# A change to a kernel

A Trainium2 kernel in Tile. Each change is traced through the code before it is run; then its result is given, and at the end why.

## The inputs

From the reference program:

~~~python
D_MODEL = 1024
BATCH = 1
SEQ = 128
DEPTH = 1
DEC_BATCH = 1
DEC_SEQ = 2048
PAST_LEN = 128
GRID_W = 64
MIX_WIDTH = D_MODEL
A_WIDTH = MIX_WIDTH // 2
B_WIDTH = MIX_WIDTH - A_WIDTH
HEAD_DIM = 64
A_HEADS = A_WIDTH // HEAD_DIM
DECAY_LORA = 64
ICLR_LORA = 64
IN_WIDTH = 4 * A_WIDTH + 4 * B_WIDTH
IN_SPLITS = tuple(int(s) for s in np.cumsum([A_WIDTH] * 4 + [B_WIDTH] * 3))
NORM_EPS = 1e-6
GN_EPS = 64e-5
kernel_name = "bidir_rwkv7_shortconv_hybrid_dit_step"
_drawn_inputs = setup_inputs
def setup_inputs(seed: int = 0) -> dict:
    key = jax.random.key(seed)
    ks = jax.random.split(key, 32)
    f32 = jnp.float32
    L = DEPTH
    def nrm(k, shape, s):
        return jax.random.normal(k, shape, f32) * s
    return {
        "x_prompt": nrm(ks[0], (BATCH, SEQ, D_MODEL), 1.0),
        "x_sample": nrm(ks[1], (DEC_BATCH, DEC_SEQ, D_MODEL), 1.0),
        "c": nrm(ks[2], (DEC_BATCH, D_MODEL), 1.0),
        "state_wkv": nrm(ks[3], (DEC_BATCH, DEPTH, 2, A_HEADS, HEAD_DIM, HEAD_DIM), 0.5),
        "c_ctx": nrm(ks[4], (D_MODEL,), 1.0),
        "w_ada": nrm(ks[5], (L, D_MODEL, 3 * D_MODEL), 0.5 * D_MODEL ** -0.5),
        "b_ada": nrm(ks[6], (L, 3 * D_MODEL), 0.02),
        "norm_g": 1.0 + nrm(ks[7], (L, D_MODEL), 0.02),
        "w_in": nrm(ks[8], (L, D_MODEL, IN_WIDTH), D_MODEL ** -0.5),
        "shift_mu": jax.random.uniform(ks[9], (L, 3, A_WIDTH), f32),
        "decay_w0": jax.random.uniform(ks[10], (L, 2, A_WIDTH), f32, -4.0, 1.0),
        "decay_down": nrm(ks[11], (L, 2, D_MODEL, DECAY_LORA), D_MODEL ** -0.5),
        "decay_up": nrm(ks[12], (L, 2, DECAY_LORA, A_WIDTH), 0.5 * DECAY_LORA ** -0.5),
        "iclr_bias": nrm(ks[13], (L, 2, A_WIDTH), 0.5),
        "iclr_down": nrm(ks[14], (L, 2, D_MODEL, ICLR_LORA), D_MODEL ** -0.5),
        "iclr_up": nrm(ks[15], (L, 2, ICLR_LORA, A_WIDTH), 0.5 * ICLR_LORA ** -0.5),
        "kk_scale": 0.85 + nrm(ks[16], (L, A_WIDTH), 0.05),
        "ka_scale": 1.0 + nrm(ks[17], (L, A_WIDTH), 0.05),
        "bonus_rk": nrm(ks[18], (L, A_WIDTH), 0.1),
        "gn_w": 1.0 + nrm(ks[19], (L, A_WIDTH), 0.02),
        "gn_b": nrm(ks[20], (L, A_WIDTH), 0.02),
        "conv_w": nrm(ks[21], (L, 3, B_WIDTH), 3.0 ** -0.5),
        "w_out": nrm(ks[22], (L, MIX_WIDTH, D_MODEL), MIX_WIDTH ** -0.5),
        "final_g": 1.0 + nrm(ks[23], (D_MODEL,), 0.02),
    }
def setup_inputs(seed=0):
    import zlib
    import numpy as np
    out = dict(_drawn_inputs(seed))
    spreads = {}
    factors = {'state_wkv': 8.0, 'gn_w': 8.0, 'gn_b': 8.0, 'final_g': 2.904}
    for name, (base, spread) in spreads.items():
        noise = np.random.default_rng([zlib.crc32(name.encode()), seed]).standard_normal(out[name].shape)
        drawn = base * np.exp(spread * noise) if base else spread * noise
        out[name] = __import__('jax').numpy.asarray(drawn.astype(out[name].dtype))
    for name, factor in factors.items():
        out[name] = (out[name] * factor).astype(out[name].dtype)
    return out
~~~

## The kernel

This version passes the check below. Parts that the changes do not touch are left out, as marked.

~~~python
import numpy as np
from contextlib import ExitStack
import concourse.bass as bass
from concourse import mybir
from concourse.masks import make_identity
F32 = mybir.dt.float32
F32R = mybir.dt.float32r
BF16 = mybir.dt.bfloat16
AF = mybir.ActivationFunctionType
ALU = mybir.AluOpType
PSUM = bass.MemoryType.PSUM
DRAM = bass.MemoryType.DRAM
NT = 2176
NCTX = 128
BLK = [(0, 384), (384, 384), (768, 384), (1152, 384), (1536, 384), (1920, 256)]
THIRD = [(0, 1), (2, 3), (4, 5)]
DEC = 0.6065306597126334
V_MU, V_W0, V_IB, V_KK, V_KA, V_RK, V_GW, V_GB, V_CW, V_NG, V_BSH, V_BSC, V_C, V_CC = (
    0, 12, 20, 28, 32, 36, 40, 44, 48, 60, 68, 76, 84, 92)
NV = 100
D_MU1, D_MUH, D_W0H, D_IBH, D_KA2, D_RKQ, D_GWH, D_GBH, D_CWH = 0, 12, 24, 32, 40, 44, 48, 52, 56
ND = 68
class Ctx:
    pass
def place(d, h):
    x = 1 - h if d == 0 else h
    return slice(x * 64, x * 64 + 64)
class Pool:
    def __init__(self, K, name, side, bufs=1, space=None):
        kw = dict(space=space) if space else {}
        self.cm = K.tc.tile_pool(name=name, bufs=bufs, side=side, reuse_waits="tile", **kw)
        self.tile = self.cm.__enter__().tile
    def close(self):
        self.cm.__exit__(None, None, None)
def phase1(K):
    nc, tc, A, S = K.nc, K.tc, K.A, K.S
    V, G, P, T = nc.vector, nc.gpsimd, nc.scalar, nc.tensor
    cp = Pool(K, "p1c", "left")
    wp = Pool(K, "p1w", "left", 2)
    hl = Pool(K, "p1h", "left", 2)
    tp = Pool(K, "p1t", "left")
    ca = Pool(K, "p1ca", "right")
    hr = Pool(K, "p1hr", "right")
    ta_ = Pool(K, "p1ta", "right")
    pmm = Pool(K, "pmm", "left", 5, PSUM)
    pax = Pool(K, "pax", "right", 3, PSUM)
    idt = cp.tile([128, 128], F32, name="idt")
    make_identity(nc, idt)
    vec = cp.tile([128, NV], F32, name="vec")
    nc.sync.dma_start(vec[:], A["vec"])
    ones = tp.tile([128, 128], F32, tag="pv", name="ones", bufs=1)
    nc.sync.dma_start(ones[:], A["cst"][:, 0:128])
    onr = cp.tile([128, 128], F32R, name="onr")
    V.tensor_copy(onr[:], ones[:])
    onf = cp.tile([128, 128], F32R, name="onf")
    V.tensor_scalar(onf[:], ones[:], 0.0, 1.0, ALU.mult, ALU.add)
    smask = ca.tile([128, 384], BF16, name="smask")
    eps = cp.tile([128, 1], F32, name="eps")
    V.memset(eps[:], 1e-6)
    nln2 = cp.tile([128, 1], F32, name="nln2")
    V.memset(nln2[:], -0.6931471805599453)
    dv = cp.tile([128, ND], F32, name="dv")
    def ts(o, i, s1, s2=None, o0=ALU.mult, o1=ALU.add, eng=V):
        if s2 is None:
            eng.tensor_scalar(o, i, s1, None, o0)
        else:
            eng.tensor_scalar(o, i, s1, s2, o0, o1)
# ... lines 68 to 75 left out
    def vcol(i):
        return vec[:, i:i + 1]
    def dcol(i):
        return dv[:, i:i + 1]
    def load_up():
        raw = ta_.tile([128, 2, 2, 512], F32, tag="x", name="upraw", bufs=1)
        for h in range(2):
            nc.sync.dma_start(raw[h * 64:h * 64 + 64], A["wup"].rearrange("n (d p) c -> p n d c", d=2))
        parts = ca.tile([128, 8, 512], F32R, tag="upx", name="ups")
        hi, lo = [parts[:, i:i + 4].rearrange("p (n d) c -> p n d c", d=2) for i in (0, 4)]
        for n in range(2):
            V.tensor_copy(hi[:, n], raw[:, n])
            V.tensor_tensor(lo[:, n], raw[:, n], hi[:, n].bitcast(F32), ALU.subtract)
            for d in range(2):
                up[n, d] = (hi[:, n, d], lo[:, n, d])
    kept = set()
    late = []
    def load_w(cb):
        w = wp.tile([128, 2, 8, 128], F32R, tag="w", name=f"w{cb}_{K.u()}", bufs=4)
        if cb in kept:
            nc.sync.dma_start(w[:].bitcast(F32), S["wsp"][cb])
            return w
        raw = wp.tile([128, 8, 128], F32, tag="wr", name=f"wr{cb}_{K.u()}", bufs=2)
        nc.sync.dma_start(raw[:], A["win"][cb])
        P.copy(w[:, 0], raw[:])
        V.tensor_tensor(w[:, 1], raw[:], w[:, 0].bitcast(F32), ALU.subtract)
        nc.sync.dma_start(S["wsp"][cb], w[:].bitcast(F32))
        kept.add(cb)
        return w
    def run(gen):
        for _ in gen:
            pass
    def make_h(j, x):
        t0, n = BLK[j]
        xt, rt = x
        hh = (hr if j in (0, 3) else hl).tile([128, 2, 8, 384], F32R, tag="h", name=f"h{j}")
        hs[j] = hh
        segs = [(0, 128, 1), (128, n, 0)] if j == 0 else [(0, n, 0)]
        for k in range(8):
# ... lines 115 to 117 left out
            for a, b, s in segs:
                c = slice(a, b)
                V.scalar_tensor_tensor(xt[:, k, c], xt[:, k, c], gs[:, k % 4, s:s + 1], rt[:, c], ALU.mult, ALU.mult)
                P.activation(hh[:, 0, k, c], xt[:, k, c], AF.Identity, bias=sh[:, k % 4, s:s + 1])
                V.scalar_tensor_tensor(hh[:, 1, k, c], xt[:, k, c], sh[:, k % 4, s:s + 1], hh[:, 0, k, c].bitcast(F32), ALU.add, ALU.subtract)
        yield 8
    def dense(w, hh, n, nm):
        ps = pmm.tile([128, 384], F32, tag="mm", name=f"mm{nm}_{K.u()}")
        products(ps, w, hh, n, range(8))
        return ps
    def products(ps, w, hh, n, ks):
        for k in ks:
            T.matmul(ps[:, :n], w[:, 0, k], hh[:, 0, k, :n], start=k == 0, stop=False)
            T.matmul(ps[:, :n], w[:, 0, k], hh[:, 1, k, :n], start=False, stop=False)
            K.dense = T.matmul(ps[:, :n], w[:, 1, k], hh[:, 0, k, :n], start=False, stop=k == 7).ins
    sc = cp.tile([128, 8, 2], F32, name="silu_c")
    th = tp.tile([128, 8, 2], F32, tag="silth", name="silth")
# ... lines 135 to 139 left out
    def load_x(j, pool=ta_, tag="x"):
        t0, n = BLK[j]
        xt = pool.tile([128, 8, 384], F32, tag=tag, name=f"x{j}")
        nc.sync.dma_start(xt[:, :, :n], A["xt"].rearrange("(k p) t -> p k t", p=128)[:, :, t0:t0 + n])
        return xt
    scp = cp.tile([128, 8, 32], F32, name="scp")
    G.memset(scp[:], 0.0)
    V.tensor_copy(scp[:, :, 0:2], sc[:])
    sel = cp.tile([128, 2], F32, name="sel")
    nc.sync.dma_start(sel[:], A["cst"][:, 512:514])
    def mod_rows(ps, wt, ks):
        for i, k in enumerate(ks):
            q = 32 * (k % 4)
            T.matmul(ps[q:q + 32, :], scp[:, k, :], wt[:, i, :], start=k < 4, stop=k >= 4)
    def parts_of(t_, n, nm, eng):
        hi = ta_.tile([128, 384], F32R, tag="hsh", name=f"hsh{nm}", bufs=1)
        lo = ta_.tile([128, 384], F32R, tag="vt", name=f"hsl{nm}", bufs=1)
        P.copy(hi[:, :n], t_[:, :n])
        eng.tensor_tensor(lo[:, :n], t_[:, :n], hi[:, :n].bitcast(F32), ALU.subtract)
        return hi, lo
    def part_sum(o, t_, n, nm, eng=G):
        hi, lo = parts_of(t_, n, nm, eng)
        ps = pax.tile([128, 384], F32, tag="ax", name=f"ps{nm}")
        T.matmul(ps[:, :n], o[:], hi[:, :n], start=True, stop=False)
        T.matmul(ps[:, :n], o[:], lo[:, :n], start=False, stop=True)
        return ps
    def norm(*a):
        run(norm_steps(*a))
        return xb[a[0]]
    def norm_steps(j, xt, eng=G):
        t0, n = BLK[j]
        acc = ta_.tile([128, 384], F32, tag="kk" if j == 1 else "nrm", name=f"ssq{j}", bufs=1)
        P.activation(acc[:, :n], xt[:, 0, :n], AF.Square)
        for k in range(1, 8):
            sq = ta_.tile([128, 384], F32, tag="t", name=f"sqx{j}_{k}", bufs=2)
# ... lines 175 to 178 left out
        ps = part_sum(onf, acc, n, f"q{j}", eng)
# ... lines 180 to 184 left out
    hsl = [hr.tile([128, 8, 512], F32, tag="h", name="wadas0")]
    hsl += [hl.tile([128, 12, 512], F32, tag="h", name=f"wadas{i}") for i in range(1, 3)]
# ... lines 187 to 190 left out
    def first_products(ws, ks):
        n = BLK[0][1]
        if ks[0] == 0:
            psf.extend(pmm.tile([128, 384], F32, tag="mm", name=f"mmf{i}_{K.u()}") for i in range(len(ws)))
        for ps, w in zip(psf[-len(ws):], ws):
            products(ps, w, hs[0], n, ks)
    psm = {}
    for i, b in enumerate((0, 2, 1, 3)):
        pr = pmm.tile([128, 512], F32, tag="mm", name=f"psrow{b}")
        for k2 in range(2):
            wt = hsl[i][:, k2 * 4:k2 * 4 + 4] if i < 3 else hsl[k2 + 1][:, 8:12]
            nc.sync.dma_start(wt, A["wada"][b][:, k2 * 4:k2 * 4 + 4])
            mod_rows(pr, wt, range(k2 * 4, k2 * 4 + 4))
        if i == 0:
# ... lines 205 to 210 left out
        rows = tp.tile([128, 512], F32, tag="pv", name=f"modrow{b}", bufs=1)
        V.tensor_copy(rows[:], pr[:])
        hf = b % 2
        if hf not in psm:
            psm[hf] = pax.tile([128, 8, 2], F32, tag="ax", name=f"psmod{hf}")
        for cb in range(4):
            T.matmul(psm[hf][:, b // 2 * 4 + cb, :], rows[:, cb * 128:(cb + 1) * 128], sel[:], start=True, stop=True)
        if b >= 2:
            gs = cp.tile([128, 4, 2], F32, name=f"gs{hf}")
            sh = cp.tile([128, 4, 2], F32, name=f"sh{hf}")
# ... lines 221 to 236 left out
    NRAW = 2
    rawl = [cp.tile([128, 6, 66], F32, name=f"rawl{i}") for i in range(NRAW)]
    rawc = [cp.tile([128, 130], F32, name=f"rawc{i}") for i in range(1)]
# ... lines 240 to 245 left out
    NPP = 1
    pp = [[ca.tile([128, 6, 65], F32, name=f"pp{d}_{i}") for i in range(NPP)] for d in range(2)]
# ... lines 248 to 250 left out
    carry = cp.tile([128, 2, 3, 64], F32, name="vcarry")
    cnt = dict(raw=0, rawc=0, pp=0)
    def rot(lst, key):
        i = cnt[key]
        cnt[key] = i + 1
        return lst[i % len(lst)]
    def lat_off(j):
        return 128 if j == 0 else 0
    def shifted(ps, j, mi, g, nm, bufs=2):
        t0, n = BLK[j]
        lo = lat_off(j)
        R = (n - lo) // 64
        rp = rot(rawl, "raw")
        P.copy(rp[:, :R, 1:65], ps[:, lo:n].rearrange("p (r c) -> p r c", c=64))
        q1 = tp.tile([128, 384], F32, tag="q1", name=f"q1{nm}_{K.u()}", bufs=2)
        P.activation(q1[:, :n], ps[:, :n], AF.Identity, scale=dcol(D_MU1 + mi * 4 + g))
        s = tp.tile([128, 384], F32, tag="sh", name=f"sh{nm}_{K.u()}", bufs=2)
        G.tensor_tensor(s[:, lo:n].rearrange("p (r c) -> p r c", c=64), rp[:, :R, 0:64], rp[:, :R, 2:66], ALU.add)
        if lo:
            rc = rot(rawc, "rawc")
            P.copy(rc[:, 1:129], ps[:, 0:128])
            V.tensor_tensor(s[:, 0:128], rc[:, 0:128], rc[:, 2:130], ALU.add)
        o = ta_.tile([128, 384], F32, tag="or" if nm == "v" else f"o{nm}", name=f"o{nm}_{K.u()}", bufs=bufs)
        V.scalar_tensor_tensor(o[:, :n], s[:, :n], dcol(D_MUH + mi * 4 + g), q1[:, :n], ALU.mult, ALU.add)
        return o
    def spill(name, g, j, t_, nm):
        t0, n = BLK[j]
        nc.sync.dma_start(S[name][g * 128:(g + 1) * 128, t0:t0 + n], t_[:, :n])
    pcsum = {}
    npair = [0, 0]
    spare = []
    def pair():
        npair[0] += 1
        nm = f"pair{npair[0]}"
        if late and npair[0] % 2:
            return wp.tile([128, 2, 384], F32, tag="wr", name=nm, bufs=2)
        return ta_.tile([128, 2, 384], F32, tag="sp", name=nm, bufs=2)
    def spill2(d, k, g, j, t_):
        t0, n = BLK[j]
        nc.sync.dma_start(S[f"ops{d}"][k:k + 2, g * 128:(g + 1) * 128, t0:t0 + n].rearrange("k p t -> p k t"), t_[:, :, :n])
    def staging(t_):
        npair[1] += 1
        if len(late) == 1:
            return wp.tile([128, 384], F32, tag="wr", name=f"stage{npair[1]}", bufs=2)
        if late:
            k = npair[1] % 8 * 384
            return spare[0][:, k:k + 384]
        return t_
    def triangles(g, j, todo):
        t0, n = BLK[j]
        nch, c0 = n // 64, t0 // 64
        ps = [pax.tile([128, 6, 64], F32, tag="ax", name=f"psA{g}_{j}_{x[0]}") for x in todo]
        for u in range(nch):
            us = slice(u * 64, u * 64 + 64)
            for h in range(2):
                r = slice(h * 64, h * 64 + 64)
                for p_, (d, al, be, _) in zip(ps, todo):
                    x, y = (be, al) if d == 0 else (al, be)
                    T.matmul(p_[place(d, h), u, :], x[r, us], y[r, us], start=True, stop=True)
        for p_, (d, _, _, t_) in zip(ps, todo):
            o = t_[:, :].rearrange("p (k u i) -> p k u i", k=2, i=32)
            P.copy(o[:, :, :nch], p_[:, :nch].rearrange("p u (k i) -> p k u i", k=2))
            for r in (slice(32, 64), slice(96, 128)):
                K.mark = P.copy(o[r, 0, :nch], p_[r, :nch, 32:64]).ins
            nc.sync.dma_start(S["at"][d, g, c0:c0 + nch].rearrange("u s b j i -> (s b j) u i"), o[:, 0, :nch])
            nc.sync.dma_start(S["lo"][d, g * 128:g * 128 + 128, c0:c0 + nch], o[:, 1, :nch])
    def mixA(g, j, ws, hh, lw, pre):
        t0, n = BLK[j]
        nch = n // 64
        c0, pc0 = t0 // 64, BLK[j - j % 2][0] // 64
        if j % 2 == 0:
            pcsum[g] = tp.tile([128, 2, 12], F32, tag="pcs", name=f"pcs{g}_{j}", bufs=2)
        pcs = pcsum[g]
        tl = lambda tag, b=1: (tp if tag == "sg" else ta_).tile([128, 384], F32, tag=tag, name=f"{tag}_{g}_{j}_{K.u()}", bufs=b)
        wk, wr_ = ws
        psk, psr = pre or (None, None)
        kS = shifted(psk or dense(wk, hh, n, "k"), j, 1, g, "k", 1)
        sq = tl("sq")
        P.activation(sq[:, :n], kS[:, :n], AF.Square, scale=vcol(V_KK + g))
        pss = part_sum(onr, sq, n, f"s{g}_{j}")
        n2 = sq
        V.tensor_scalar(n2[:, :n], pss[:, :n], 1e-24, None, ALU.max)
        V.reciprocal(n2[:, :n], n2[:, :n])
        kk = tl("kk")
# ... lines 335 to 337 left out
        rS = shifted(psr or dense(wr_, hh, n, "r"), j, 0, g, "r", 1)
        kds, todo = [], []
        for d in range(2):
            cs = slice(g * 128, g * 128 + 128)
            def lup(which):
                ps = pmm.tile([128, 384], F32, tag="mm", name=f"up{which}_{K.u()}")
                hi, lo = up[which, d]
                x = lw[which * 2 + d]
                T.matmul(ps[:, :n], hi[:, cs], x[:, :n], start=True, stop=False)
                T.matmul(ps[:, :n], lo[:, cs], x[:, :n], start=False, stop=True)
                return ps
            psw = lup(0)
# ... lines 350 to 358 left out
            c3 = c[:, :n].rearrange("p (a b) -> p a b", b=64)
            P.activation(pt[:, :nch, 1 - d:65 - d], c3, AF.Exp)
            P.activation(c[:, :n], c[:, :n], AF.Exp, bias=nln2[:], scale=-1.0)
            psa = lup(1)
# ... lines 363 to 366 left out
            al, rh = ar[:, d], ar[:, 1 - d]
            V.tensor_tensor(v3(al), v3(kk), pt[:, :nch, d:64 + d], ALU.mult)
            V.tensor_tensor(v3(rh), v3(rS), pt[:, :nch, 1 - d:65 - d], ALU.mult)
            spill2(d, 2 * d, g, j, ar)
            G.tensor_copy(pcs[:, d, c0 - pc0:c0 - pc0 + nch], pt[:, :nch, 64 - 64 * d])
            kd = tl("kd", 2)
            P.activation(kd[:, :n], ta[:, :n], AF.Identity, bias=dcol(D_KA2 + g), scale=vcol(V_KA + g))
# ... lines 374 to 379 left out
            spill2(d, 2 - 2 * d, g, j, kb)
            todo.append((d, al, be, staging(ta)))
            if not late or d:
                triangles(g, j, todo)
                todo = []
            kds.append(kd)
        if j % 2:
            nc.sync.dma_start(S["pc"][g * 128:(g + 1) * 128, :, pc0:c0 + nch], pcs[:, :, :c0 + nch - pc0])
        bs = kds[0]
        V.tensor_tensor(bs[:, :n], kds[0][:, :n], kds[1][:, :n], ALU.add)
        V.scalar_tensor_tensor(bs[:, :n], bs[:, :n], dcol(D_RKQ + g), rS[:, :n], ALU.mult, ALU.mult)
        psb = part_sum(onr, bs, n, f"b{g}_{j}")
        bsum = tl("bsum", 2)
        P.copy(bsum[:, :n], psb[:, :n])
        return bsum
    def gateA(g, j, ws, hh, bsum):
        t0, n = BLK[j]
        nch = n // 64
        tl = lambda tag, b=1: (tp if tag == "sg" else ta_).tile([128, 384], F32, tag=tag, name=f"{tag}_{g}_{j}_{K.u()}", bufs=b)
        wv, wg = ws
        vS = shifted(dense(wv, hh, n, "v"), j, 2, g, "v", 1)
        psv = pax.tile([128, 3, 128], F32, tag="ax", name=f"psv{g}_{j}")
        for i in range(n // 128):
            T.transpose(psv[:, i, :], vS[:, i * 128:(i + 1) * 128], idt[:])
        vt = (wp if late else ta_).tile([128, 3, 128], F32, tag="wr" if late else "vt", name=f"vt{g}_{j}", bufs=2 if late else 1)
        c0 = 1 if lat_off(j) else 0
        if c0:
            P.copy(vt[:, 0], psv[:, 0])
        heads = lambda x: x[:, c0:n // 128].rearrange("p i (h c) -> p i h c", h=2)
        m = n // 128 - c0
        mn = ta_.tile([128, 3, 2], F32, tag="vmean", name=f"vmean{g}_{j}", bufs=1)
        V.tensor_reduce(mn[:, :m], heads(psv), mybir.AxisListType.X, ALU.add)
        V.scalar_tensor_tensor(heads(vt), mn[:, :m].unsqueeze(3).broadcast_to((128, m, 2, 64)), -1.0 / 64, heads(psv), ALU.mult, ALU.add)
        for i in range(2):
            nc.sync.dma_start(S["vt"][g, :, t0 // 64 + i:t0 // 64 + nch:2], vt[i * 64:i * 64 + 64, :nch // 2])
        psg = dense(wg, hh, n, "g")
        tg = tl("sg", 2)
# ... lines 417 to 424 left out
    def convB(g, j, ws, hh):
        t0, n = BLK[j]
        lo = lat_off(j)
        R = (n - lo) // 64
# ... lines 429 to 431 left out
        ct = tp.tile([128, 384], F32, tag="q1", name=f"ct{g}_{j}", bufs=2)
        P.copy(ct[:, :n], psc[:, :n])
        psu = dense(wu, hh, n, "u")
        cw = [dcol(D_CWH + i * 4 + g) for i in range(3)]
        def taps(o, prev, mid, nxt):
            ts(o, mid, cw[1])
            if prev is not None:
                V.scalar_tensor_tensor(o, prev, cw[0], o, ALU.mult, ALU.add)
            if nxt is not None:
                V.scalar_tensor_tensor(o, nxt, cw[2], o, ALU.mult, ALU.add)
        o = tp.tile([128, 7, 64], F32, tag="ob", name=f"ob{g}_{j}", bufs=2)
# ... lines 443 to 453 left out
        pv = tp.tile([128, 8, 64], F32, tag="pv", name=f"pv{g}_{j}", bufs=1)
# ... lines 455 to 471 left out
    def gateB(g, j, ws, hh, conv):
        o, oc, back, m = conv
        t0, n = BLK[j]
        lo = lat_off(j)
        R = (n - lo) // 64
# ... lines 477 to 479 left out
        sg = tp.tile([128, 384], F32, tag="sg", name=f"sgb{g}_{j}", bufs=2)
# ... lines 481 to 483 left out
        bsv = tp.tile([128, 7, 64], F32, tag="pv", name=f"bsv{g}_{j}", bufs=1)
        dst = S["mixT"][512 + g * 128:640 + g * 128]
        if lo:
            V.tensor_tensor(oc, oc, sg[:, 0:128], ALU.mult)
            V.tensor_tensor(oc, oc, psb[:, 0:128], ALU.mult)
            nc.sync.dma_start(dst[:, 0:128], oc)
        V.tensor_tensor(bsv[:, 1:1 + R, :], r3(sg[:, lo:n]), r3(psb[:, lo:n]), ALU.mult)
        if g >= 2:
# ... lines 492 to 497 left out
        tok = t0 + lo - 64 * back
        nc.sync.dma_start(dst[:, tok:tok + 64 * m], o[:, :m, :])
    def gate_rows():
        for b in range(2):
            pr = pmm.tile([128, 512], F32, tag="mm", name=f"psgr{b}")
            for k2 in range(4):
                wt = wp.tile([128, 2, 512], F32, tag="wr", name=f"wgate{b}{k2}", bufs=2)
                nc.sync.dma_start(wt[:], A["wada"][4 + b][:, k2 * 2:k2 * 2 + 2])
                mod_rows(pr, wt, (k2 * 2, k2 * 2 + 1))
                yield
            rows = tp.tile([128, 512], F32, tag="pv", name=f"gaterow{b}", bufs=1)
            P.copy(rows[:], pr[:])
            yield
            yield
            pg = pmm.tile([2, 512], F32, tag="mm", name=f"psgate{b}")
            T.matmul(pg[:], sel[:], rows[:], start=True, stop=True)
            gr = tp.tile([2, 512], F32, tag="pv", name=f"gate{b}", bufs=1)
            nc.sync.dma_start(gr[:], A["bgate"][:, b * 512:(b + 1) * 512].broadcast_to((2, 512)))
            V.tensor_tensor(gr[:], pg[:], gr[:], ALU.add)
            nc.sync.dma_start(S["gate"][:, b * 512:(b + 1) * 512], gr[:])
    up = {}
    def lora_down(j, wd, wi, pre):
        n = BLK[j][1]
        nm = j % 2
        lw = [ta_.tile([128, 384], F32R, tag=f"lw{i}_{nm}", name=f"lw{i}_{j}") for i in range(4)]
        for which, (w, fn) in enumerate(((wd, AF.Tanh), (wi, AF.Copy))):
            ps = pre[which] if pre else dense(w, hs[j], n, f"l{which}")
            f = tp.tile([128, 384], F32, tag="q1", name=f"lf{which}_{j}", bufs=2)
            P.activation(f[:, :n], ps[:, :n], fn)
            for d in range(2):
                a, b = slice(d * 64, d * 64 + 64), slice(64 - d * 64, 128 - d * 64)
                t_ = lw[which * 2 + d]
                V.tensor_copy(t_[a, :n], f[a, :n])
                V.tensor_tensor(t_[b, :n], f[a, :n], t_[a, :n].bitcast(F32), ALU.subtract)
        return lw
    def coming(j, j2):
        yield from norm_steps(j, load_x(j))
        yield from make_h(j, xb[j])
        yield from norm_steps(j2, load_x(j2))
    for t3, js in enumerate(THIRD):
        wd, wi = wlora if t3 == 0 else (load_w(32), load_w(33))
        lws, pre, conv, sums = {}, {}, {}, {}
        if t3:
            late.append(t3)
        more = coming(*THIRD[t3 + 1]) if t3 < 2 else iter(())
        WA, WB = ((4, 0), (8, 12)), ((20, 24), (28, 16))
        early = gate_rows() if t3 == 0 else iter(())
        def prepare(j):
            if j not in hs:
                if t3 == 0:
                    pre[0] = psf[2:]
                    mraw = ta_.tile([128, 384], F32, tag="t", name="smaskraw", bufs=2)
                    nc.sync.dma_start(mraw[:], A["cst"][:, 128:512])
                    V.tensor_copy(smask[:], mraw[:])
                run(make_h(j, xb[j]))
            lws[j] = lora_down(j, wd, wi, psf[:2] if j == 0 else None)
# ... lines 554 to 580 left out
        def partB(g, j, h, wb):
            if h == 0:
                conv[g, j] = convB(g, j, wb, hs[j])
            else:
                gateB(g, j, wb, hs[j], conv.pop((g, j)))
# ... lines 586 to 589 left out
        if t3 == 2:
            spare.append(ta_.tile([128, 3072], F32, tag="x", name="stages", bufs=1))
            early = K.ahead1(hr.tile([128, 6144], F32, tag="h", name="inv"))
# ... lines 593 to 607 left out
        for _ in early:
# ... lines 609 to 634 left out
SCR = {}
# ... lines 636 to 638 left out
NST = 17
LA = 3
ROUND = "f b L L S u b S b S S U S T U S L S B S L B B".split()
ROUND_END = "f b L L u S b S b S U S T U S L L S B S B B S".split()
def phase2(K):
    nc, tc, A, S = K.nc, K.tc, K.A, K.S
    V, G, P, T = nc.vector, nc.gpsimd, nc.scalar, nc.tensor
    D = nc.sync.dma_start
    B = Ctx()
    O = Ctx()
# ... lines 649 to 651 left out
    H = (slice(0, 64), slice(64, 128))
    def setup_first():
        O.r0 = Pool(K, "p2r0", "right")
        O.rI = Pool(K, "p2rI", "right")
        O.fg = Pool(K, "p2fg", "right")
        O.pm = Pool(K, "p2m", "right", 2, PSUM)
        O.p2 = None
        one = O.r0.tile([128, 706], F32, name="consts")
        D(one[:], A["one"])
        B.mF = one[:, 0:256].rearrange("p (i t) -> p i t", t=128)
        B.mE, B.mG = [one[:, k:k + 128].rearrange("p (i t) -> p i t", t=64) for k in (256, 384)]
        B.I2, B.idt, B.hm = one[:, 512:576], one[:, 576:704], one[:, 704:706]
        B.ops, B.low = {}, {}
        stage_place(O.r0, 0)
        B.hold = [O.r0.tile([128, 2, 8, 64], F32, tag=f"o2{d}", name=f"o2{d}", bufs=1) for d in range(2)]
        B.fg = [O.fg.tile([128, 2, 3, 2, 8, 64], F32, name=f"fg{d}") for d in range(2)]
        for d in range(2):
            for x in range(2):
                for h in range(2):
                    V.tensor_copy(B.fg[d][H[h], x, 0, h], B.I2[H[h]].unsqueeze(1).broadcast_to((64, 8, 64)))
        B.zb = O.r0.tile([128, 2, 8, 64], F32, tag="zb", name="zb", bufs=1)
    def stage_place(pool, i):
        B.ops[i] = [pool.tile([128, 2, 8, 64], F32, tag=f"o{i}{d}", name=f"o{i}{d}", bufs=1) for d in range(2)]
        B.low[i] = pool.tile([128, 2, 8, 32], F32, tag=f"a{i}", name=f"a{i}", bufs=1)
    def spare(name, dt, tag):
        pool = O.rI if tag == "ab" else O.l1 if tag[:2] in ("ab", "o1", "o3") else O.r0
        return pool.tile([128, 1024], dt, tag=tag, name=name, bufs=1)
    def setup_rest():
        D = P.dma_start
# ... lines 681 to 685 left out
        vec = cp.tile([128, 4], F32, name="vec2")
        D(vec[:], A["vec"][:, V_GW:V_GW + 4])
        B.gwh = cp.tile([128, 4], F32, name="gwh")
        V.tensor_scalar(B.gwh[:], vec[:], 0.5, None, ALU.mult)
        B.geps = cp.tile([128, 1], F32, name="geps")
        V.memset(B.geps[:], 64e-5)
        B.pc = cp.tile([64, 2, 8, 34], F32, name="pc")
        for d in range(2):
            D(B.pc[:, d], S["pc"][:, d].rearrange("(e c) n -> c e n", c=64))
        for i in (1, 3):
            stage_place(O.l1, i)
        B.ops[2] = B.hold
        B.low[2] = O.l1.tile([128, 2, 8, 32], F32, tag="a2", name="a2", bufs=1)
    def ps_tile(shape, name):
        O.n += 1
        if O.pm is not None and (O.n % 5 < 2 or O.p2 is None):
            return O.pm.tile(shape, F32, tag="m", name=name)
        return O.p2.tile(shape, F32, tag="s", name=name)
    def copy(dst, src, negate=False):
        if negate:
            P.activation(dst, src, AF.Copy, scale=-1.0)
        else:
            P.copy(dst, src)
    def behind(r, ins):
        if ins is not None:
            tc.add_manual_dep(r.ins, ins.name, mybir.DependencyInfo(mybir.DependencyClass.NoSync, mybir.DependencyReason.DATA), reason="order")
    def mm(*a, **k):
        r = T.matmul(*a, start=True, stop=True, **k)
        K.first = r.ins
        if O.line:
            behind(r, O.last)
            O.last = r.ins
    def tr(*a):
        r = T.transpose(*a)
        if O.line:
            behind(r, O.last)
            O.last = r.ins
    def tl(shape, tag, b, pool=None, dt=F32):
        return (pool or O.l0).tile(shape, dt, tag=tag, name=f"{tag}_{K.u()}", bufs=b)
# ... lines 725 to 729 left out
    def half(g, n):
        h = n if g.d == 0 else 1 - n
        return slice(h * 4, h * 4 + 4)
    def partL(s, after=None):
        st = Ctx()
        st.g = []
        st.low = B.low[s % (LA + 1)]
        for gi, (d, units, blk) in enumerate(stages[s]):
            g = Ctx()
            st.g.append(g)
            g.d, g.units, g.blk = d, units, blk
            g.ops = B.ops[s % (LA + 1)][d]
            src = S[f"ops{d}"][0:4:3]
            if blk is None:
                for k in range(2):
                    D(g.ops[:, k].rearrange("p (g u) t -> p g (u t)", u=2), src[k, :, 0:128].rearrange("(g p) t -> p g t", p=128))
            else:
                p, c0 = units[0]
                D(g.ops[:].rearrange("p k u t -> p k (u t)"), src[:, p * 128:(p + 1) * 128, c0 * 64:(c0 + 8) * 64].rearrange("k p t -> p k t"))
        for gi, g in enumerate(st.g):
            src = S["lo"][g.d]
            if g.blk is None:
                D(st.low[:, gi].rearrange("r (p u) i -> r p (u i)", u=2), src[:, 0:2].rearrange("(p r) u i -> r p (u i)", r=128))
            else:
                p, c0 = g.units[0]
                behind(D(st.low[:, gi], src[p * 128:p * 128 + 128, c0:c0 + 8]), after)
        return st
    def partI(s, after=None):
        if s < 6:
            ab = B.hold[s % 2][:].rearrange("p k u t -> p (k u t)").rearrange("p (j i) -> p j i", i=32)
        else:
            ab = tl([128, 32, 32], "ab2" if s % 2 else "ab", 1, O.l1 if s % 2 else O.rI)
        load_I(s, ab, after or O.scaled)
        solve(s, ab, tl([128, 16, 32], "zt", 2, O.rI), tl([128, 512], "ztmp", 1, O.rI), tl([128, 16], "dgp", 1, O.rI), O.solved)
    def ahead1(x):
        ab = [x[:, k * 1024:k * 1024 + 1024].rearrange("p (j i) -> p j i", i=32) for k in range(2)]
        zt = [x[:, 2048 + k * 512:2560 + k * 512].rearrange("p (a b) -> p a b", b=32) for k in range(2)]
        for _ in range(4):
            yield
        for k in range(2):
            load_I(k, ab[k], K.mark)
        yield
        for k in range(2):
            for _ in range(2):
                yield
            solve(k, ab[k], zt[k], x[:, 5120:5632], x[:, 5632:5648], K.mark)
            yield
    def load_I(s, ab, after):
        for gi, (d, units, blk) in enumerate(stages[s]):
            for h in range(2):
                dst = ab[h * 64 + gi * 32:h * 64 + gi * 32 + 32].rearrange("p j i -> p (j i)")
                if blk is None:
                    src = S["at"][d, :, 0:2].rearrange("p u s b j i -> p (u s b) (j i)")
                else:
                    src = S["at"][d, units[0][0], units[0][1]:units[0][1] + 8].rearrange("u s b j i -> (u s b) (j i)")
                behind(D(dst, src), after)
    def solve(*a):
        for _ in solve_steps(G, *a):
            pass
    def solve_steps(eng, s, ab, zt, tmp, dg, after):
# ... lines 790 to 798 left out
        for m in range(15):
# ... lines 800 to 803 left out
            for r in range(2):
                last = eng.tensor_tensor(zt[:, :kn, j + 2:32], zt[:, :kn, j + 2:32], tv[:, :, r], ALU.subtract).ins
            if m % 4 == 0:
                yield
# ... lines 808 to 810 left out
    def by_vector(s, d):
        x = [B.fg[d][:, k, 2].rearrange("p h u t -> p (h u t)") for k in range(2)]
        ab = x[0].rearrange("p (j i) -> p j i", i=32)
        load_I(s, ab, K.dense)
        yield
        yield from solve_steps(V, s, ab, x[1][:, 0:512].rearrange("p (a b) -> p a b", b=32), x[1][:, 512:1024],
                               O.rI.tile([128, 16], F32, tag="dgv", name=f"dgv{s}", bufs=1), K.dense)
    def first_states(g, D):
        for u, (p, c) in enumerate(g.units):
            if g.blk is None and c == g.d:
                G.memset(g.sv[0:64, u], 0.0)
            elif g.blk is not None and c == (2 if g.d == 0 else 33):
                D(g.sv[0:64, u], S["sti"][:, g.d, 2 * p:2 * p + 2, :])
    def center_states():
        x = O.rI.tile([64, 16, 64], F32, tag="ab", name="st0", bufs=1)
        D(x[:], A["st0"].rearrange("k d h v -> k (d h) v"))
        mn = O.rI.tile([64, 16], F32, tag="dgp", name="st0mean", bufs=1)
        V.tensor_reduce(mn[:], x[:], mybir.AxisListType.X, ALU.add)
        V.tensor_scalar(mn[:], mn[:], -1.0 / 64, None, ALU.mult)
        V.tensor_tensor(x[:], x[:], mn[:].unsqueeze(2).broadcast_to((64, 16, 64)), ALU.add)
        D(S["sti"].rearrange("k d h v -> k (d h) v"), x[:])
    def load_v(dst, units, D):
        p, c0 = units[0]
        if p == units[-1][0]:
            D(dst.rearrange("t u h v -> t u (h v)"), S["vt"][p, :, c0:c0 + 8])
        else:
            D(dst.rearrange("t (g u) h v -> t g (u h v)", u=2), S["vt"][:, :, 0:2].rearrange("g t u c -> t g (u c)"))
    def load_half(g, us, D):
        p, c0 = g.units[us.start]
        src = S[f"ops{g.d}"][1:3]
        for h in range(2):
            dst = B.fg[g.d][H[h], :, g.op, h, us].rearrange("c k u t -> c k (u t)")
            if g.blk is not None:
                D(dst, src[:, p * 128 + h * 64:p * 128 + h * 64 + 64, c0 * 64:(c0 + 4) * 64].rearrange("k c t -> c k t"))
            else:
                for k in range(2):
                    D(dst[:, k].rearrange("c (g t) -> c g t", t=128), src[k, :, 0:128].rearrange("(g h c) t -> h c g t", h=2, c=64)[h][:, p:p + 2])
    def states(s, st):
        D = nc.sync.dma_start if s else P.dma_start
        for g in st.g:
            g.sv = tl([128, 8, 2, 64], "sv", 4)
            load_v(g.sv[64:128], g.units, D)
            first_states(g, D)
    def partW(s, st):
        D = nc.sync.dma_start if s else P.dma_start
        for g in st.g:
            g.E, g.F = [], []
            g.op = 1 + s % 2
            g.io = slice(0, g.op + 1, g.op)
            g.gs, g.fs = B.fg[g.d][:, 0], B.fg[g.d][:, 1]
        for n in range(2):
            for g in st.g:
                load_half(g, half(g, n), D)
            if n == 0:
                if s:
                    states(s, st)
                st.zc = tl([128, 16, 32], "zc", 1, O.r0)
                for h in range(2):
                    D(st.zc[h:128:2], S["zt"][s][h].rearrange("u s b q i -> (s b q) u i"))
            def product(k, x, nm):
                ps = [ps_tile([128, 4, 128], f"ps{nm}{s}_{gi}_{n}") for gi in range(2)]
                for i in range(4):
                    for gi, g in enumerate(st.g):
                        u = half(g, n).start + i
                        for h in range(2):
                            mm(ps[gi][place(g.d, h), i, :].rearrange("p (b t) -> p b t", b=2), g.ops[H[h], k, u, :], B.fg[g.d][H[h], x, g.io, h, u])
                return ps
            ps = product(0, 1, "F")
            for gi, g in enumerate(st.g):
                g.F.append(tl([128, 4, 128], "F", 4, O.r0))
                V.tensor_tensor(g.F[n][:], ps[gi][:], B.mF[:, g.d].unsqueeze(1).broadcast_to((128, 4, 128)), ALU.mult)
            yield
            ps = product(1, 0, "G")
            for gi, g in enumerate(st.g):
                us = half(g, n)
                for h in range(2):
                    r = place(g.d, h)
                    V.tensor_tensor(g.gs[H[1 - h], g.op, h, us], ps[gi][r, :, 64:128], B.mG[r, g.d].unsqueeze(1).broadcast_to((64, 4, 64)), ALU.mult)
                    copy(g.gs[H[1 - h], 0, h, us], ps[gi][r, :, 0:64])
            yield
    def partU(s, st):
        zr = tl([128, 16, 32], "zr", 1, O.r0)
        r = V.transpose(zr[:].rearrange("p u i -> p (u i)"), st.zc[:].rearrange("p u i -> p (u i)"))
        behind(r, O.scaled)
        yield
        pu = ps_tile([128, 16, 32], f"psU{s}")
        rows = [(slice(sl * 64, sl * 64 + 32), slice(sl * 64 + 32, sl * 64 + 64)) for sl in range(2)]
        for u in range(16):
            for r0, r1 in rows:
                mm(pu[r1, u, :], st.low[r0, u // 8, u % 8], zr[r0, u, :])
        for r0, r1 in rows:
            copy(zr[r1], pu[r1])
        yield
        pw = ps_tile([128, 16, 32], f"psW{s}")
        for u in range(16):
            for r0, r1 in rows:
                mm(pw[r0, u, :], zr[r1, u, :], st.zc[r1, u, :])
        zf = B.zb[:].rearrange("p d u c -> p (d u) c")
        for j in range(2):
            P.activation(zf[:, :, j * 32:j * 32 + 32], st.zc[:], AF.Identity, scale=B.hm[:, j:j + 1])
        for r0, r1 in rows:
            copy(zf[r0, :, 32:64], pw[r0], True)
        yield
    ynew = {}
    held = {}
    pend = []
    def partB(s, st):
        for n in range(2):
            px = [ps_tile([128, 4, 128], f"psX{s}_{gi}_{n}") for gi in range(2)]
            for i in range(4):
                for gi, g in enumerate(st.g):
                    u = half(g, n).start + i
                    for h in range(2):
                        r = place(g.d, h)
                        mm(px[gi][H[1 - h], i, :], B.zb[r, gi, u, :], g.F[n][r, i, :])
            for gi, g in enumerate(st.g):
                for h in range(2):
                    copy(g.fs[H[1 - h], g.io, h, half(g, n)], px[gi][H[1 - h]].rearrange("p u (b t) -> p b u t", b=2), True)
            yield
            for h2 in range(2):
                for gi, g in enumerate(st.g):
                    if h2 == 0:
                        g.E.append(tl([128, 4, 2, 128], "E", 4))
                    us = half(g, n)
                    k = (h2 if g.d == 0 else 1 - h2) * 2
                    lt, rt = (g.fs, g.gs) if g.d == 0 else (g.gs, g.fs)
                    pe = ps_tile([128, 2, 2, 128], f"psE{s}_{gi}_{n}{h2}")
                    for i in range(2):
                        u = us.start + k + i
                        for hd in range(2):
                            for x in range(2):
                                mm(pe[H[x], i, hd, :].rearrange("p (b t) -> p b t", b=2), lt[:, x * g.op, hd, u], rt[:, g.io, hd, u])
                    to = lambda c: g.E[n][:, k:k + 2, :, c].rearrange("p a b c -> p (a b) c")
                    of = lambda c: pe[:].rearrange("p a b c -> p (a b) c")[:, :, c]
                    V.tensor_tensor(to(H[1]), of(H[1]), B.mE[:, g.d].unsqueeze(1).broadcast_to((128, 4, 64)), ALU.mult)
                    copy(to(H[0]), of(H[0]))
                yield
    def partS(s, st, nxt):
        sp = {}
        for i in range(8):
            for gi, g in enumerate(st.g):
# ... lines 952 to 954 left out
                u = u if d == 0 else 7 - u
                p, c = g.units[u]
                lastc = c == ((1 if d == 0 else 0) if ctx else (33 if d == 0 else 2))
                sv = g.sv
# ... lines 959 to 962 left out
                if i % 4 == 0:
                    sp[gi] = O.pS.tile([128, 4, 2, 64], F32, tag="S", name=f"psS{s}_{gi}_{i}")
                for hd in range(2):
                    for x in H:
                        mm(sp[gi][x, q, hd, :], g.E[n][:, k, hd, x], sv[:, u, hd, :])
                if not (lastc and not ctx):
                    if ctx and lastc:
# ... lines 970 to 979 left out
                    r = V.tensor_tensor(dst, sp[gi][0:64, q], B.pc[0:64, d, 2 * p:2 * p + 2, c:c + 1].broadcast_to((64, 2, 64)), ALU.mult)
                    O.scaled = r.ins
                    if ctx and lastc:
                        D(S["nst"][:, d, 2 * p:2 * p + 2, :], so[:])
                if i % 4 == 3:
                    outputs(g.units[0][0], g.blk, m, sp[gi])
            yield
    def outputs(p, blk, m, ps):
        y, there = ynew.setdefault((p, blk), (None, []))
        if y is None:
            y = tl([128, 4, 128], "y", 5)
            ynew[p, blk] = y, there
        r = slice(m * 64, m * 64 + 64)
        src = ps[64:128].rearrange("p q h v -> p q (h v)")
        if m in there:
            V.tensor_tensor(y[r], src, y[r], ALU.add)
        else:
            copy(y[r], src)
        there.append(m)
        if len(there) == 4:
            ynew.pop((p, blk))
            pend.append(finish(p, blk, y))
    def finish(p, blk, y):
        t0 = NCTX + 512 * blk if blk is not None else 0
        sg = tl([128, 512], "sg", 1)
        if blk is None:
            parts = [(pp_, slice(pp_ * 128, pp_ * 128 + 128)) for pp_ in range(4)]
        else:
            parts = [(p, slice(0, 512))]
        def fetch(nm, t_):
            if blk is None:
                D(t_[:].rearrange("p (g t) -> p g t", t=128), S[nm][:, 0:128].rearrange("(g p) t -> p g t", p=128))
            else:
                D(t_[:], S[nm][p * 128:(p + 1) * 128, t0:t0 + 512])
        fetch("sg", sg)
        heads = lambda x: x.rearrange("p q (h v) -> p (q h) v", h=2)
# ... lines 1016 to 1048 left out
        K.mixed[blk] = K.mixed.get(blk, 0) + 1
        yield
    sts = {}
    K.mixed = {}
# ... lines 1053 to 1056 left out
        B.back = O.solved
# ... lines 1058 to 1074 left out
        for _ in vec:
            pass
        B.bb = bb
    def main():
# ... lines 1079 to 1082 left out
        bb = B.bb
        O.line = True
        next(bb)
        sts[2] = partL(2, K.first)
# ... lines 1087 to 1091 left out
        for s in range(NST):
# ... lines 1093 to 1096 left out
            own, bb = bb, partB(s + 1, sts[s + 1]) if more else nil
            todo = [pend.pop(0) for _ in range(len(pend) if s > NST - 4 else min(1, len(pend)))]
            if s == NST - 3:
                O.pm.close()
# ... lines 1101 to 1103 left out
            if s == NST - 1:
                run(own)
                O.line = False
                O.fg.close()
                run(tail)
                tail = K.tail()
                for f in todo:
                    run(f)
            gens = dict(L=W, b=own, u=uu, U=uu, B=bb, S=partS(s, st, sts.get(s + 1)))
            for c in (ROUND if s < NST - 2 else ROUND_END if more else "S" * 8):
                if c == "f":
                    for f in todo:
                        for _ in range(3):
                            next(f, None)
                elif c == "T":
                    for f in todo:
                        run(f)
                else:
# ... lines 1122 to 1136 left out
    K.early, K.main, K.spare, K.ahead1 = early, main, spare, ahead1
# ... lines 1138 to 1141 left out
    one = np.ones((64, 64), np.float32)
    m = np.ones((128, 6, 128), np.float32)
    row, col = r[:, None], r[None, :]
# ... lines 1145 to 1154 left out
def phase3(K):
    nc, tc, A, S = K.nc, K.tc, K.A, K.S
    V, G, P, T = nc.vector, nc.gpsimd, nc.scalar, nc.tensor
    D = nc.sync.dma_start
    O = Ctx()
    wk = {}
    CONV, ATT = (4, 5, 6, 7), (0, 1, 2, 3)
    TILES = [5, 6, 7, 8, 9, 10, 11, 12, 0, 13, 14, 15, 16, 1, 2, 3, 4]
    AHEAD = TILES[:2]
    z0 = {}
    def load_raw(k):
        raw = O.r.tile([128, 1024], F32, tag="raw", name=f"woraw{k}", bufs=2)
        D(raw[:], A["wout"][k * 128:(k + 1) * 128, :])
        return raw
    def load_k(k, hi, lo, eng, raw=None):
        copy = P.copy if raw is None else G.tensor_copy
        raw = raw or load_raw(k)
        copy(hi[:], raw[:])
        eng.tensor_tensor(lo[:], raw[:], hi[:].bitcast(F32), ALU.subtract)
        wk[k] = (hi, lo)
    def load_m(pool, i, ks, b, copy=P.copy, eng=V):
        t0 = i * 128
        a = "c" if ks is CONV else "a"
        mx = O.r.tile([128, 4, 128], F32, tag="raw", name=f"mx{a}{i}", bufs=2)
        D(mx[:], S["mixT"].rearrange("(k p) t -> p k t", p=128)[:, ks[0]:ks[0] + 4, t0:t0 + 128])
        mh = pool.tile([128, 4, 128], F32R, tag=f"mh{a}", name=f"mh{a}{i}", bufs=b)
        ml = pool.tile([128, 4, 128], F32R, tag=f"ml{a}", name=f"ml{a}{i}", bufs=b)
        copy(mh[:], mx[:])
        eng.tensor_tensor(ml[:], mx[:], mh[:].bitcast(F32), ALU.subtract)
        return mh, ml
    def products(ps, ms, cs, ks, start, stop):
        mh, ml = ms
        for n, k in enumerate(ks):
            hi, lo = wk[k]
            T.matmul(ps[:], mh[:, n], hi[:, cs], start=start and n == 0, stop=False)
            T.matmul(ps[:], mh[:, n], lo[:, cs], start=False, stop=False)
            T.matmul(ps[:], ml[:, n], hi[:, cs], start=False, stop=stop and n == 3)
    HALF = [slice(0, 512), slice(512, 1024)]
    def weights():
        O.r = Pool(K, "p3r", "left")
        O.pr = Pool(K, "p3pr", "right", 2, PSUM)
        O.pu = O.pr
        O.raw = [load_raw(k) for k in CONV[:2]]
    def ahead():
        yield
        for n, k in enumerate(CONV):
            load_k(k, *[K.spare(f"wo{a}{k}", F32R, f"o{k - 3}{m}") if n < 2 else O.r.tile([128, 1024], F32R, name=f"wo{a}{k}") for m, a in enumerate("hl")], G, O.raw[n])
# ... lines 1202 to 1204 left out
        for i in AHEAD:
# ... lines 1206 to 1208 left out
            for h in range(2):
                ps = O.pr.tile([128, 512], F32, tag="u", name=f"psa{i}_{h}")
# ... lines 1211 to 1213 left out
    def tail():
        O.l = Pool(K, "p3l", "right")
        for k in ATT:
            load_k(k, *[K.spare(f"wo{a}{k}", F32R, ("o00", "o01", "o30", "o31", "zb")[k * 2 + n]) if k * 2 + n < 5 else O.l.tile([128, 1024], F32R, name=f"wo{a}{k}") for n, a in enumerate("hl")], G)
        gb = O.l.tile([128, 2, 1024], F32, name="gb")
        for s in range(2):
            D(gb[:, s], S["gate"][s:s + 1, :].broadcast_to((128, 1024)))
        fg = O.l.tile([128, 1024], F32, name="fg")
        D(fg[:], A["fg"].broadcast_to((128, 1024)))
        eps = O.l.tile([128, 1], F32, name="eps3")
        V.memset(eps[:], 1e-6)
        yield
        def tl(shape, tag, i, dt=F32, b=2):
            return O.l.tile(shape, dt, tag=tag, name=f"{tag}{i}", bufs=b)
        for i in TILES:
# ... lines 1229 to 1239 left out
            for n, cs in enumerate(HALF):
                ps = O.pu.tile([128, 512], F32, tag="u", name=f"psu{i}_{cs.start}")
# ... lines 1242 to 1258 left out
    def rest(gen):
        O.pl = Pool(K, "p3pl", "left", 6, PSUM)
        O.pu = O.pl
        for _ in gen:
            pass
        for p in (O.pl, O.pr, O.l, O.r):
            p.close()
    K.weights, K.ahead, K.tail, K.rest = weights, ahead, tail, rest
def layout3(I):
    f = lambda n: np.asarray(I[n], np.float32)
    return dict(wout=np.ascontiguousarray(f("w_out")[0]), bgate=np.ascontiguousarray(f("b_ada")[:, 2048:]),
                fg=np.ascontiguousarray(f("final_g")[None]))
def build(nc, tc, A, outs):
    K = Ctx()
    K.nc, K.tc, K.A = nc, tc, A
    n = [0]
    def u():
        n[0] += 1
        return n[0]
    K.u = u
    K.S = dict(outs)
# ... lines 1280 to 1287 left out
def kernel(**inputs):
# ... lines 1289 to 1291 left out
    L = {**layout(inputs), **layout2(inputs), **layout3(inputs)}
    nc = _bacc.Bacc("TRN2", target_bir_lowering=False, num_devices=1)
    arrays = {f"in_{k}": v for k, v in L.items()}
    A = {k: nc.dram_tensor(f"in_{k}", v.shape, F32, kind="ExternalInput").ap() for k, v in L.items()}
    outs = {"y": nc.dram_tensor("out_y", (NT, 1024), F32, kind="ExternalOutput").ap(),
            "nst": nc.dram_tensor("out_nst", (64, 2, 8, 64), F32, kind="ExternalOutput").ap()}
# ... lines 1298 to 1303 left out
~~~

## The check

Each version is built for the chip and then run in the instruction-level simulator with its race detector on. The run must end, and the outputs must be finite and agree with the reference within bounds. A version can fail by a data race, a semaphore race, a deadlock, NaN or inf, wrong values, a read of memory that it has not written, or a refusal by the build. The simulator fills memory that was never written with NaN and refuses most reads of bytes that still belong to an earlier tile. Tile gives a tile its slot at its first write; tiles of one tag take their slots in the order in which the code first writes them, while other ready work may be reordered; a deadlock over slots is found when the kernel is built.

## Change 1, to the kernel above

~~~diff
--- before.py
+++ after.py
@@ -22,8 +22,8 @@
 ND = 68
 class Ctx:
     pass
-def place(d, h):
-    x = 1 - h if d == 0 else h
+def place(d, h, c=0):
+    x = (1 - h if d == 0 else h) ^ (c & 1)
     return slice(x * 64, x * 64 + 64)
 class Pool:
     def __init__(self, K, name, side, bufs=1, space=None):
@@ -299,19 +299,23 @@
     def triangles(g, j, todo):
         t0, n = BLK[j]
         nch, c0 = n // 64, t0 // 64
-        ps = [pax.tile([128, 6, 64], F32, tag="ax", name=f"psA{g}_{j}_{x[0]}") for x in todo]
+        split = 3 - len(todo)
+        m = nch // split
+        ps = [[pax.tile([128, 6 // split, 64], F32, tag="ax", name=f"psA{g}_{j}_{x[0]}_{k}") for k in range(split)] for x in todo]
         for u in range(nch):
             us = slice(u * 64, u * 64 + 64)
             for h in range(2):
                 r = slice(h * 64, h * 64 + 64)
                 for p_, (d, al, be, _) in zip(ps, todo):
                     x, y = (be, al) if d == 0 else (al, be)
-                    T.matmul(p_[place(d, h), u, :], x[r, us], y[r, us], start=True, stop=True)
+                    T.matmul(p_[u % split][place(d, h, c0 + u), u // split, :], x[r, us], y[r, us], start=True, stop=True)
         for p_, (d, _, _, t_) in zip(ps, todo):
             o = t_[:, :].rearrange("p (k u i) -> p k u i", k=2, i=32)
-            P.copy(o[:, :, :nch], p_[:, :nch].rearrange("p u (k i) -> p k u i", k=2))
-            for r in (slice(32, 64), slice(96, 128)):
-                K.mark = P.copy(o[r, 0, :nch], p_[r, :nch, 32:64]).ins
+            for k in range(split):
+                q = slice(k, nch, split)
+                P.copy(o[:, :, q], p_[k][:, :m].rearrange("p u (k i) -> p k u i", k=2))
+                for r in (slice(32, 64), slice(96, 128)):
+                    K.mark = P.copy(o[r, 0, q], p_[k][r, :m, 32:64]).ins
             nc.sync.dma_start(S["at"][d, g, c0:c0 + nch].rearrange("u s b j i -> (s b j) u i"), o[:, 0, :nch])
             nc.sync.dma_start(S["lo"][d, g * 128:g * 128 + 128, c0:c0 + nch], o[:, 1, :nch])
     def mixA(g, j, ws, hh, lw, pre):
@@ -873,7 +877,7 @@
                     for gi, g in enumerate(st.g):
                         u = half(g, n).start + i
                         for h in range(2):
-                            mm(ps[gi][place(g.d, h), i, :].rearrange("p (b t) -> p b t", b=2), g.ops[H[h], k, u, :], B.fg[g.d][H[h], x, g.io, h, u])
+                            mm(ps[gi][place(g.d, h, g.units[u][1] if nm == "F" else 0), i, :].rearrange("p (b t) -> p b t", b=2), g.ops[H[h], k, u, :], B.fg[g.d][H[h], x, g.io, h, u])
                 return ps
             ps = product(0, 1, "F")
             for gi, g in enumerate(st.g):
@@ -921,7 +925,7 @@
                 for gi, g in enumerate(st.g):
                     u = half(g, n).start + i
                     for h in range(2):
-                        r = place(g.d, h)
+                        r = place(g.d, h, g.units[u][1])
                         mm(px[gi][H[1 - h], i, :], B.zb[r, gi, u, :], g.F[n][r, i, :])
             for gi, g in enumerate(st.g):
                 for h in range(2):
~~~

### Trace

1. The hunks in order.
- `place`: new argument `c`; the 64-partition half is flipped when `c` is odd.
- `triangles`, allocation: `split = 3 - len(todo)`, `m = nch // split`; each entry of `todo` gets `split` PSUM tiles of tag "ax" in `pax` (3 slots), shape `[128, 6 // split, 64]`.
- `triangles`, matmul: output goes to tile `u % split`, column block `u // split`, half `place(d, h, c0 + u)`.
- `triangles`, copies: one set per tile, into `o[:, :, q]` with `q = slice(k, nch, split)`. The DMAs to `S["at"]` and `S["lo"]` are unchanged.
- `product` in `partW`: the F output half is flipped by the chunk number `g.units[u][1]`; G passes 0.
- `partB`: `r`, used for `B.zb` and `g.F[n]`, is flipped by the same number.

2. Values of `split`. `if not late or d: triangles(g, j, todo)`. In the first third (`j` = 0, 1) `late` is empty, `todo` has one entry, `split` = 2, `nch` = 6, `m` = 3: two tiles of `[128, 3, 64]`. Later `todo` has two entries, `split` = 1, `m` = `nch` = 6 (4 for `j` = 5): two tiles of `[128, 6, 64]`. Either way two "ax" tiles are live, each at most 1536 bytes per partition, padded to one bank, against 3 slots. Could a third and fourth be held? `pss` is read before the `d` loop and `psb` is written after it, so the slots suffice.

3. Coverage, `split` = 2. `u` = 0, 2, 4 write tile 0 blocks 0, 1, 2; `u` = 1, 3, 5 write tile 1 blocks 0, 1, 2; both `h` cover both halves. `slice(0, 6, 2)` and `slice(1, 6, 2)` have 3 elements each, equal to `m`, so `o[:, :, q]` of shape (128, 2, 3, 32) matches the source, and all six `u` are written before the DMAs read `o[:, 0, :nch]` and `o[:, 1, :nch]`. The copies are fp32 on ScalarE, stepping along the free axis, starting at partitions 0, 32, 96. All matmuls have `start=True, stop=True`, and such a start clears bits, not data, so earlier blocks survive.

4. Row tiles in `triangles`. The operands `x[r, us]` start at partition 0 for `h` = 0 and 64 for `h` = 1: two row tiles. The Trainium skill, "PSUM — Partial Sum Buffer", states that two TensorE writes from different row tiles of one tiling mode into one bank and quadrant collide, and that matmuls start and complete in program order; Tile gives two TensorE instructions queue order only. Before the change each half of a bank was written by one row tile only. With `split` = 2, tile `k` holds chunks of one parity (`c0` = 0 or 6), so a half still belongs to one `h`. That case is closed by `p_[u % split]`.

5. The same with `split` = 1, `j` = 2, `c0` = 12. Call the banks A (`d` = 0) and B (`d` = 1). Written order:
- `u` = 0, `h` = 0: A 64:128, B 0:64 (row tile 0)
- `u` = 0, `h` = 1: A 0:64, B 64:128 (row tile 64)
- `u` = 1, `h` = 0: A 0:64, B 64:128 (row tile 0)
- `u` = 1, `h` = 1: A 64:128, B 0:64 (row tile 64)

A 0:64 is written by row tile 64 and two instructions later by row tile 0. Can the two overlap? Between them stands B 64:128 from row tile 64, which uses the same array rows as the first write and another column group. The Trainium skill, "TensorE: Matmul & The Clock Gate", states that matmuls on different array tiles run concurrently with starts a few nanoseconds apart. The three matmuls occupy tiles (64,0), (64,64), (0,0): all distinct. In-order completion does not keep their write streams apart. No wait lies between them: the engine of both is TensorE, and these are bare `T.matmul` calls. The pattern repeats at every step of `u`, last at `j` = 5, `u` = 2 to 3. The suspicion stays open: different row tiles, one bank and quadrant pair, nothing but queue order.

6. Row tiles in `product(0, 1, "F")`. `ps[gi]` is `[128, 4, 128]` fp32, 2048 bytes, one bank. The row tile is `H[h]`. For a latent stage the loads read `c0:c0 + 8`, so the chunks are consecutive and parity alternates with `i`; for the context stage the chunks are 0, 1, 0, 1. For `d` = 0, even chunk then odd:
- `i` = 0: `h` = 0 to 64:128, `h` = 1 to 0:64
- then two matmuls of the other group, other bank
- `i` = 1: `h` = 0 to 0:64, `h` = 1 to 64:128

Partitions 0:64 of the bank get row tile 64, then row tile 0, three instructions apart. The two in between (`d` = 1) sit on tiles (0, a) and (64, b). In `mm`, `behind` adds only a `NoSync` edge, which fixes order and not completion, and only when `O.line` is set. Here too the half has changed its row tile without a semaphore.

7. Row tiles in `partB`. The output is `px[gi][H[1 - h], i, :]`; the row tile is `r`. For `d` = 0: `i` = 0 gives `h` = 0 rows 64:128 into output 64:128, `h` = 1 rows 0:64 into output 0:64; `i` = 1 gives `h` = 0 rows 0:64 into output 64:128. Each output half of the bank now alternates row tiles with `i`, where it had one before. Third site of the same hazard.

8. Values. Does the flip stay consistent? `o`'s partitions go to `S["at"]` as `(s b j)`, so `s` is the placed half, flipped for odd `c0 + u`. `load_I` carries `(u s b)` along, `st.zc` reads `S["zt"][s][h]` back as `(s b q) u i`, and `partU` loops both `sl` alike with `st.low` from `S["lo"]`, which carries the same flip. `B.zb[r, gi, u, :]` and `g.F[n][r, i, :]` are then read at `place(g.d, h, g.units[u][1])`, the global chunk number, as is `c0 + u` with `c0 = t0 // 64`. The mask `B.mF[:, g.d]` is applied over all 128 partitions; whether its halves are equal is built in `layout2`, and the middle of `solve_steps` is also left out. G keeps `place(g.d, h)` at both its write and its reads. The printed lines show no mismatch.

9. Unwritten reads and space. Both halves of every F and X block are written each trip before the VectorE and ScalarE reads, since `h` = 0, 1 map to opposite halves for any `c`. No SBUF tile is added and the "ax" slot stays one bank.

10. Weighing. Slots, shapes, coverage and index consistency close in steps 2, 3, 8 and 9. What remains is the same bank and quadrants written by TensorE from two row tiles with queue order alone: in `triangles` from the second third on, then in the F products and in `partB`. The `triangles` site comes first, at `j` = 2, with only one matmul on a third array tile between the two writes. Some doubt remains over whether intervening matmuls separate the phase 2 pairs; the Trainium skill does not say. The forecast is a PSUM bank conflict reported as a data race.

Verdict before the run: it fails with a data race (chance of passing: 36 in 100).

### Result

The version failed with a data race.

~~~text
PsumBankConflict: PSUM bank conflict (core 0): PE WRITE(psA0_2_0_0_4188) and the earlier PE WRITE(psA0_2_0_0_4188) both use PSUM bank 7, partitions 0-31, and nothing orders them: the earlier instruction is PE instruction #2177 and engine PE is only synchronized with PE instructions through #2148. PSUM collision: two Tensor Engine matmuls from different row tiles (stationary operands at SBUF partitions 64 and 0, tiling mode 64x64) write the same PSUM bank quadrant (partitions 0-63 and 0-63) without ordering. The PE array runs different row tiles of one tiling mode concurrently; on trn2 this is NRT error 1004 (PSUM_COLLISION) at 4 or more fp32 columns per matmul and silently wrong sums at 1-2 columns.
Prior Instruction I-4192 :  PE Matmult out=[dt.float32@psA0_2_0_0_4188_set:[[384, 64], [1, 64]]] in=[dt.float32@pair33_4146_set+49152:[[768, 64], [1, 64]], dt.float32@pair34_4154_set+49536:[[768, 64], [1, 64]]] start_tensor_calc=True stop_tensor_calc=True tile_size=(64, 64) tile_position=(64, 0) 
Current Instruction I-4194 :  PE Matmult out=[dt.float32@psA0_2_0_0_4188_set+64:[[384, 64], [1, 64]]] in=[dt.float32@pair33_4146_set+64:[[768, 64], [1, 64]], dt.float32@pair34_4154_set+448:[[768, 64], [1, 64]]] start_tensor_calc=True stop_tensor_calc=True tile_size=(64, 64) tile_position=(0, 0) 
~~~

## Trying a fix

Step 5 found this: with `split` = 1, psA0_2_0_0_4188 takes I-4192 from row tile 64 and I-4194 from row tile 0 into partitions 0-63 of bank 7, in queue order only. Steps 6 and 7 name the other two sites, mended here too.

~~~diff
--- before.py
+++ after.py
@@ -384,7 +384,6 @@
             spill2(d, 2 - 2 * d, g, j, kb)
             todo.append((d, al, be, staging(ta)))
-            if not late or d:
-                triangles(g, j, todo)
-                todo = []
+            triangles(g, j, todo)
+            todo = []
             kds.append(kd)
         if j % 2:
@@ -877,11 +876,13 @@
                     for gi, g in enumerate(st.g):
                         u = half(g, n).start + i
+                        e, q = (i % 2, 2 * gi + i // 2) if nm == "F" else (0, i)
                         for h in range(2):
-                            mm(ps[gi][place(g.d, h, g.units[u][1] if nm == "F" else 0), i, :].rearrange("p (b t) -> p b t", b=2), g.ops[H[h], k, u, :], B.fg[g.d][H[h], x, g.io, h, u])
+                            mm(ps[gi ^ e][place(g.d, h, g.units[u][1] if nm == "F" else 0), q, :].rearrange("p (b t) -> p b t", b=2), g.ops[H[h], k, u, :], B.fg[g.d][H[h], x, g.io, h, u])
                 return ps
             ps = product(0, 1, "F")
             for gi, g in enumerate(st.g):
                 g.F.append(tl([128, 4, 128], "F", 4, O.r0))
-                V.tensor_tensor(g.F[n][:], ps[gi][:], B.mF[:, g.d].unsqueeze(1).broadcast_to((128, 4, 128)), ALU.mult)
+                for e in range(2):
+                    V.tensor_tensor(g.F[n][:, slice(e, 4, 2)], ps[gi ^ e][:, 2 * gi:2 * gi + 2], B.mF[:, g.d].unsqueeze(1).broadcast_to((128, 2, 128)), ALU.mult)
             yield
             ps = product(1, 0, "G")
@@ -927,8 +928,10 @@
                     for h in range(2):
                         r = place(g.d, h, g.units[u][1])
-                        mm(px[gi][H[1 - h], i, :], B.zb[r, gi, u, :], g.F[n][r, i, :])
+                        mm(px[gi ^ (i % 2)][H[1 - h], 2 * gi + i // 2, :], B.zb[r, gi, u, :], g.F[n][r, i, :])
             for gi, g in enumerate(st.g):
+                us = half(g, n)
                 for h in range(2):
-                    copy(g.fs[H[1 - h], g.io, h, half(g, n)], px[gi][H[1 - h]].rearrange("p u (b t) -> p b u t", b=2), True)
+                    for e in range(2):
+                        copy(g.fs[H[1 - h], g.io, h, slice(us.start + e, us.start + 4, 2)], px[gi ^ e][H[1 - h], 2 * gi:2 * gi + 2].rearrange("p u (b t) -> p b u t", b=2), True)
             yield
             for h2 in range(2):
~~~

One direction per `triangles` call gives `split` = 2, so each bank holds one chunk parity. In phase 2, tile `gi ^ e` joins even chunks of one direction with odd chunks of the other, giving each half one row tile. PSUM tile counts stay two. Risks are the earlier staging writes, the stepped copies, and wrong values from left-out mask lines that the first fault hid. The printed order favours a pass. Chance of passing: 80 in 100.

The patched version passed the check.

The pass confirms that the patched kernel no longer meets the conflict and that its values agree; it was not run on a chip. The patch cures the fault by giving each bank half one row tile. It gives up the joint `triangles` call for both directions. Each group's reads of the F products in `partW` and of `px` in `partB` now touch both banks, so they also wait for the other group's matmuls. The reads of the G products still touch one bank per group. No run tested the phase 2 hunks alone.

## Why change 1 failed

The rule comes from the message and the Trainium skill, "PSUM — Partial Sum Buffer": matmuls from different row tiles of one tiling mode must not write one bank and quadrant unordered. That page gives the error from 4 fp32 columns up; these matmuls write 64, so an overlap harms a chip too.

In the first kernel `place(d, h)` kept each half on one row tile. The first kernel and the patched version still put two row tiles on different quadrants of one bank. The vendor text quoted on that page forbids sharing the bank; the message objects per quadrant. On a chip: not run.

The trace in hindsight. Steps 4 and 5 decided the case and hold: the result confirms that one matmul on a third array tile does not order the two writes. The failing run stopped in `triangles`, so the doubt in step 10 about the F products and `partB` stays open; the patch changed those sites before a run could report them. Steps 6 and 7 took chunk parities and group order partly from `stages`, whose construction is not printed, and the patch leans on the same parities. Step 8 rested on left-out lines of `solve_steps` and `layout2`; the patched version keeps the flip by chunk number, and its pass shows that the values agree.

To carry over. When a change makes a matmul's PSUM output partitions depend on a loop index, list for each bank and quadrant the start partitions of the operands that write it; two different row tiles of one tiling mode with queue order alone can collide, even at different columns. A split over PSUM tiles must be checked for every value of the split factor, including 1.
